# A change to a kernel

A Trainium2 kernel in Tile. Each change is traced through the code before it is run; then its result is given, and at the end why.

## The inputs

From the reference program:

~~~python
D_MODEL = 1024
BATCH = 1
SEQ = 512
DEPTH = 2
DEEPNORM_ALPHA = (2 * DEPTH) ** 0.25
DEEPNORM_BETA = (8 * DEPTH) ** -0.25
LN_EPS = 1e-5
RMS_EPS = 1e-6
NUM_BUCKETS = 32
REL_MAX_DIST = 2048
REL_HEADS = 4
GDN_HEADS = 6
GDN_DK = 128
GDN_DV = 128
GDN_CONV = 4
GDN_CHUNK = 64
GDN_QK = GDN_HEADS * GDN_DK
GDN_V = GDN_HEADS * GDN_DV
SWA_CONFIGS = ((128, 1), (512, 4), (2048, 16))
SWA_GROUPS = len(SWA_CONFIGS)
SWA_HEADS = 4
SWA_HEAD_DIM = 64
SWA_BLOCK = 128
SWA_QKV = SWA_GROUPS * SWA_HEADS * SWA_HEAD_DIM
SWA_OUT = SWA_HEADS * SWA_HEAD_DIM
DIFF_HEADS = 4
DIFF_HEAD_DIM = 64
DIFF_QK = DIFF_HEADS * 2 * DIFF_HEAD_DIM
DIFF_V = DIFF_HEADS * 2 * DIFF_HEAD_DIM
Q_BLOCK = 128
GLA_HEADS = 4
GLA_DK = 64
GLA_DV = 128
GLA_GATE_RANK = 16
GLA_GATE_TAU = 16.0
GLA_CHUNK = 64
GLA_QK = GLA_HEADS * GLA_DK
GLA_V = GLA_HEADS * GLA_DV
D_FF = 2816
FFN_CONV = 3
EVEN_SIZES = (GDN_QK, GDN_QK, GDN_V, GDN_V, GDN_HEADS, GDN_HEADS, SWA_QKV, SWA_QKV, SWA_QKV)
~~~

The reference program's inputs, by name, type and shape:

~~~text
x: float32 [1, 512, 1024]
rel_bias: float32 [32, 4]
w_in_even: float32 [1, 1024, 5388]
gdn_conv_w: float32 [1, 4, 2304]
gdn_a_log: float32 [1, 6]
gdn_dt_bias: float32 [1, 6]
gdn_norm_w: float32 [1, 128]
w_out_even: float32 [1, 1024, 1024]
w_in_odd: float32 [1, 1024, 3088]
diff_lambda: float32 [1, 4, 64]
diff_norm_w: float32 [1, 128]
gla_w_gate: float32 [1, 16, 256]
gla_b_gate: float32 [1, 256]
gla_norm_w: float32 [1, 128]
w_out_odd: float32 [1, 1024, 1024]
ffn_w_up: float32 [2, 1024, 5632]
ffn_conv_w: float32 [2, 3, 5632]
ffn_conv_b: float32 [2, 5632]
ffn_w_down: float32 [2, 2816, 1024]
ln_g: float32 [2, 2, 1024]
ln_b: float32 [2, 2, 1024]
~~~

## The kernel

This version passes the check below. Parts that the changes do not touch are left out, as marked.

~~~python
import math
from contextlib import ExitStack
import numpy as np
import concourse.bass as bass
import concourse.tile as tile
from concourse import mybir
F32 = mybir.dt.float32
F32R = mybir.dt.float32r
I32 = mybir.dt.int32
AF = mybir.ActivationFunctionType
ALU = mybir.AluOpType
AX = mybir.AxisListType
PSUM = bass.MemoryType.PSUM
P = 128
S = 512
# ... lines 16 to 58 left out
U_GG = U_D0 + 22
U_GLA = U_GG + 1
# ... lines 61 to 68 left out
ODD_SEQ = "0D12G3abcd"
# ... lines 70 to 72 left out
LEAD = 3
# ... lines 74 to 82 left out
EVEN = dict(hop=500.0, burst=900, slack=300.0, serial=True, turn=350, tables=False, urge=2, ahead=2, mean=6000, gates=5000,
            taken=500, lse=3000)
ODD = dict(hop=400.0, burst=1e9, slack=300.0, serial=False, turn=150, tables=False, urge=2, ahead=2, taken=500)
# ... lines 86 to 127 left out
class Scratch:
# ... lines 129 to 132 left out
    def room(self, own=False):
        return sum(isinstance(i, int) or not own for i in self.free)
    def get(self, name, own=False):
        n = next(j for j, i in enumerate(self.free) if isinstance(i, int) or not own)
        i = self.free.pop(n)
        if isinstance(i, int):
            x = self.pool.tile([P, S], F32, name=self.t.nm(name), tag=f"x{i}", bufs=1)
        else:
            x = i[1][:, i[0], :]
        self.of[id(x)] = (i, x)
        return x
    def put(self, *xs):
        for x in xs:
            self.free.append(self.of.pop(id(x))[0])
class Trunk:
# ... lines 148 to 158 left out
    def setup(self):
# ... lines 160 to 193 left out
        self.V, self.A = Eng(self, "DVE", nc.vector), Eng(self, "ACT", nc.scalar)
        self.G, self.T = Eng(self, "POOL", nc.gpsimd), Eng(self, "PE", nc.tensor)
        self.enter(EVEN)
        for what, a, e in START:
            if what == "x":
                hi, lo = self.xh[:, a, :], self.xl[:, a, :]
                nc.scalar.copy(out=hi, in_=self.h[:, a, :])
                nc.vector.tensor_tensor(out=lo, in0=self.h[:, a, :], in1=hi.bitcast(F32), op=ALU.subtract)
            else:
                u, w = first[what]
                self.split(u, *w, nc.scalar, nc.vector, slice(a * P, e * P))
# ... lines 205 to 211 left out
    def run(self, chain, prio=1):
        c = Chain(chain, self.clk["PE"], prio)
        self.chains.append(c)
        self.poll(self.burst)
        return c
# ... lines 217 to 226 left out
        last, before = None, t0
# ... lines 228 to 263 left out
    def until(self, ok):
        if not ok():
            self.poll()
        while not ok():
            self.step()
# ... lines 269 to 272 left out
    def fetch(self, u):
# ... lines 274 to 276 left out
        self.A.copy(out=wh, in_=raw)
        on_pool = u in POOL_SPLIT
        yield 0, "POOL" if on_pool else "DVE"
        (self.G if on_pool else self.V).tensor_tensor(out=wl, in0=raw, in1=wh.bitcast(F32), op=ALU.subtract)
        self.pre[u] = (wh, wl)
    def ask(self, u):
        if u not in self.pre and u not in self.asked:
            self.asked[u] = self.run(self.fetch(u), 2)
    def tile_of(self, u, ahead):
# ... lines 286 to 290 left out
        self.until(lambda: u in self.pre)
        w = self.pre.pop(u)
        ps = self.dps()
# ... lines 294 to 300 left out
    def by_token(self, us, n, chunk, ahead, take):
# ... lines 302 to 305 left out
        for i, u in enumerate(us):
# ... lines 307 to 311 left out
            self.until(lambda: u in self.pre)
# ... lines 313 to 341 left out
    def bias_table(self):
        X, V, G, A, T = self.X, self.V, self.G, self.A, self.T
        yield BIAS_AT
        while X.room() < 12 or X.room(True) < 5:
            yield None
        tiles = [X.get("rb", True), X.get("rp", True)]
        rb, hi, lo = tiles[0][0:33, 0:4], tiles[1][0:33, 0:4], tiles[1][0:33, 4:8]
        G.memset(rb, NEG)
        G.dma_start(rb[0:32, :], self.relb)
        hi, lo = hi.bitcast(F32R), lo.bitcast(F32R)
        tab = self.tc.dram_tile([4, L_TAB], F32, name="tab")
        parts = []
        for a in range(0, L_TAB, S):
# ... lines 355 to 358 left out
            parts.append((a, n, oh, tb))
        yield 4000
        A.copy(out=hi, in_=rb)
        V.tensor_tensor(out=lo, in0=rb, in1=hi.bitcast(F32), op=ALU.subtract)
        yield 0
        for a, n, oh, tb in parts:
            ps = self.sps("ptab")
            oh = oh.bitcast(F32R)
            T.matmul(ps[0:4, :n], lhsT=hi, rhs=oh, start=True, stop=False)
            T.matmul(ps[0:4, :n], lhsT=lo, rhs=oh, start=False, stop=True)
# ... lines 369 to 383 left out
    def unit(self, u, pool=None):
        nc = self.nc
        if u in self.asked:
            self.until(lambda: u in self.pre)
# ... lines 388 to 396 left out
        nc.tensor.matmul(ps, lhsT=wh, rhs=ah, start=first, stop=False)
        nc.tensor.matmul(ps, lhsT=wh, rhs=al, start=False, stop=False)
        nc.tensor.matmul(ps, lhsT=wl, rhs=ah, start=False, stop=last)
    def split(self, u, raw, wh, wl, A, V, w=slice(0, KD * P)):
        if u in NARROW:
            raw, lo = (x[:, w].rearrange("p (k n) -> p k n", n=P) for x in (raw, wh))
            hi = lo[:, :, 0:64]
            raw, lo = raw[:, :, 0:64], lo[:, :, 64:P]
        else:
            raw, hi, lo = raw[:, w], wh[:, w], wl[:, w]
        A.copy(out=hi, in_=raw)
        V.tensor_tensor(out=lo, in0=raw, in1=hi.bitcast(F32), op=ALU.subtract)
# ... lines 409 to 418 left out
    def sps(self, n="ps"):
# ... lines 420 to 440 left out
    def add_norm(self, gemm, idx, nxt, nh):
        nc, tc = self.nc, self.tc
        h, last, pin = self.h, not nxt, tc.keep_in_program_order
        V, G, A = nc.vector, nc.gpsimd, nc.scalar
        with tc.tile_pool(name=f"ln{idx}", bufs=1, reuse_waits="tile") as lp:
# ... lines 446 to 448 left out
            def square(ft, a, e):
                q = lp.tile([P, S], F32, name=self.nm("sq"), tag="sq", bufs=2)
# ... lines 451 to 458 left out
            def parts(x):
                hi, lo = (lp.tile([P, S], F32R, name=self.nm(i), tag="sq", bufs=2) for i in ("hi", "lo"))
                A.copy(out=hi, in_=x)
                V.tensor_tensor(out=lo, in0=x, in1=hi.bitcast(F32), op=ALU.subtract)
                return hi, lo
# ... lines 464 to 472 left out
            p1, p2 = parts(s1)
            def pilot():
# ... lines 475 to 477 left out
                A.copy(out=pil, in_=pp)
                self.logexp()
                for ft in range(4, 8):
                    V.scalar_tensor_tensor(out=h[:, ft, :], in0=h[:, ft, :], scalar=ALPHA, in1=pil,
                                           op0=ALU.mult, op1=ALU.subtract)
                for ft in range(4):
                    G.tensor_tensor(out=h[:, ft, :], in0=h[:, ft, :], in1=pil, op=ALU.subtract)
# ... lines 485 to 494 left out
            def rest(a, e, mid=None):
# ... lines 496 to 501 left out
            def stats(a, e):
# ... lines 503 to 510 left out
                V.tensor_tensor(out=rs, in0=sd, in1=rs, op=ALU.subtract)
# ... lines 512 to 514 left out
            def norm(a, e, mean, sd):
                def centre(ft):
                    V.tensor_tensor(out=h[:, ft, a:e], in0=h[:, ft, a:e], in1=mean, op=ALU.subtract)
                for ft in range(AHEAD):
                    centre(ft)
                for ft in range(8):
# ... lines 521 to 530 left out
                    if not last:
                        G.tensor_tensor(out=self.xl[:, ft, a:e], in0=hs, in1=xh.bitcast(F32), op=ALU.subtract)
# ... lines 533 to 541 left out
            rest(0, HS)
            rest(HS, S, first)
# ... lines 544 to 548 left out
    def mixed(self, o, order):
        nc = self.nc
        for k in order:
            nc.scalar.copy(out=self.xh[:, k, :], in_=o[k])
            nc.vector.tensor_tensor(out=self.xl[:, k, :], in0=o[k], in1=self.xh[:, k, :].bitcast(F32), op=ALU.subtract)
# ... lines 554 to 565 left out
    def ffn(self, layer, nxt):
        nc, tc = self.nc, self.tc
        V, G, A = nc.vector, nc.gpsimd, nc.scalar
        u0, d0 = (U_F0, U_D0) if layer == 0 else (U_F1, U_D1)
        with tc.tile_pool(name=f"ff{layer}", bufs=1) as fp:
# ... lines 571 to 573 left out
            for n, ps in enumerate(self.stream(range(u0, u0 + 2 * NF))):
# ... lines 575 to 587 left out
                else:
                    V.scalar_tensor_tensor(out=y, in0=y, scalar=b, in1=gate, op0=ALU.add, op1=ALU.mult)
                    A.copy(out=ah[:, f, :], in_=y)
                    G.tensor_tensor(out=al[:, f, :], in0=y, in1=ah[:, f, :].bitcast(F32), op=ALU.subtract)
# ... lines 592 to 607 left out
    def even(self):
        nc, tc = self.nc, self.tc
        V, A = self.V, self.A
        o = {}
        mp = tc.alloc_tile_pool(name="even", bufs=1, reuse_waits="tile")
        X = self.X = Scratch(self, mp, 43, self.h)
# ... lines 614 to 629 left out
            return range(U_Z + i, U_Z + i + 1)
        units = [U_AB] + [u for x in seq for u in of(x)]
        def tile_of(u):
            return self.tile_of(u, units[units.index(u) + 1 :][: self.plan["ahead"]])
        self.run(self.bias_chain(bg), 2)
        wa, wb = (self.pre.pop(u) for u in units[:2])
        pa, pb = self.dps(), self.dps()
        for k in range(KD + 1):
            if k < KD:
                self.narrow(pa, wa, k, self.xh[:, k, :], self.xl[:, k, :])
            if k:
                self.mm3(pb, wb, k - 1, self.xh[:, k - 1, :], self.xl[:, k - 1, :], k == 1, k == KD)
        self.clk["PE"] += 1067 * KD
        self.run(self.gates(pa, g, t1))
        heads = {}
        def lane(hds):
            for hd in hds:
                while len(heads.get(hd, ())) < 3 or "dt" not in g or X.room() < HEAD_ROOM:
                    yield None
                yield from self.gdn_head(hd, *heads[hd], g, o, t1)
        def conv(ps, y, tile_i, q, tiles):
            A.activation(out=y, in_=ps, func=AF.Copy, scale=self.p("gconv", tile_i * 4 + 3))
            for sft in (1, 2, 3):
                yield 0, "DVE"
                V.scalar_tensor_tensor(out=y[:, sft:], in0=ps[:, : S - sft], scalar=self.p("gconv", tile_i * 4 + 3 - sft),
                                       in1=y[:, sft:], op0=ALU.mult, op1=ALU.add)
            while "dt" not in g:
                yield None
            yield 0, "ACT"
            A.activation(out=q, in_=y, func=AF.Silu)
            X.put(y)
            yield self.plan["taken"]
            tiles.append(q)
        for i in range(LANES):
            self.run(lane(range(i, GH, LANES)))
        self.run(self.gdn_out(g, o))
        taken = [[], []]
        vts = [[], [], []]
        def pairs():
            for pair in range(2):
                yield from self.swa_pair(pair, taken[pair], vts, bg, o, mp, t1)
        self.run(pairs())
        def take(ps, x, d, out):
            A.copy(out=x.rearrange("p (r s) -> p r s", r=d), in_=ps.rearrange("p (s r) -> p r s", r=d))
            yield self.plan["taken"]
            out.append(x)
        def zgate(hd, ps, zs):
            A.activation(out=zs, in_=ps, func=AF.Silu)
            while "out" not in g:
                yield None
            yield 0, "DVE"
            V.tensor_tensor(out=o[hd], in0=o[hd], in1=zs, op=ALU.mult)
            X.put(zs)
        def keep_in(ps, x, out):
            A.copy(out=x, in_=ps)
            yield self.plan["taken"]
            out.append(x)
        def values(i, u):
            def chunk(x, c):
                return x.rearrange("p (s r) -> p r s", r=4)[:, c, :] if i else x[:, c * P : (c + 1) * P]
            def take_(b, ps):
                self.until(lambda: X.room() >= 1)
                self.run(keep_in(ps, X.get("vt"), vts[i]), 2)
            self.by_token(range(u, u + 2), HS, chunk, units[units.index(u) + 2 :], take_)
        for x in seq:
            u, i = of(x)[0], int(x[1])
            if x[0] == "h":
                heads[i] = []
                for j, off in enumerate((6, 0, 12)):
                    ps = pb if u + j == units[1] else tile_of(u + j)
                    self.until(lambda: X.room() >= TILE_ROOM)
                    self.run(conv(ps, X.get("cv"), off + i, X.get("qkv"), heads[i]), 2)
            elif x[0] == "q":
# ... lines 703 to 711 stand in the diff
                    self.run(take(ps, X.get("sq"), 4 if int(x[2]) else 1, taken[i]), 2)
            elif x[0] == "v":
                values(i, u)
            else:
                ps = tile_of(u)
                self.until(lambda: X.room() >= 1)
                self.run(zgate(i, ps, X.get("zs")), 2)
        self.drain()
        self.mixed(o, EVEN_ORDER)
        mp.release()
        for k in range(KD):
            nc.sync.dma_start(self.h[:, k, :], self.xt[:, k, :])
        self.out_proj(U_OE, EVEN_ORDER, 0, range(U_F0, U_F0 + 3))
    def bias_chain(self, bg):
        yield from self.bias_table()
        self.toeplitz(bg[0], O_G0, 256)
        self.toeplitz(bg[1], O_G1, P)
        self.toeplitz(bg[2], O_G2, P)
    def gates(self, ps, g, t1):
        nc, tc, X = self.nc, self.tc, self.X
        V, A, T = self.V, self.A, self.T
        R = 38
        z, t, gb, eg = X.get("z"), X.get("t"), X.get("gb"), X.get("eg")
        self.logexp()
        A.copy(out=z[0:R, :], in_=ps[64 : 64 + R, :])
        V.tensor_tensor(out=z[0:R, :], in0=ps[0:R, :], in1=z[0:R, :], op=ALU.add)
        A.activation(out=z[0:R, :], in_=z[0:R, :], func=AF.Identity, scale=self.p("gsc")[0:R], bias=self.p("gbi")[0:R])
        A.activation(out=t[0:R, :], in_=z[0:R, :], func=AF.Abs)
        A.activation(out=t[0:R, :], in_=t[0:R, :], func=AF.Exp, scale=-1.0)
        A.activation(out=t[0:R, :], in_=t[0:R, :], func=AF.Ln, bias=self.one[0:R])
        V.scalar_tensor_tensor(out=t[0:R, :], in0=z[0:R, :], scalar=0.0, in1=t[0:R, :], op0=ALU.max, op1=ALU.add)
        A.activation(out=gb[0:R, :], in_=t[0:R, :], func=AF.Exp, scale=-1.0)
        al = t1("al", 1, 1)
        A.activation(out=al[32:R], in_=self.p("alog")[32:R], func=AF.Exp)
        V.tensor_scalar(out=t[32:R, :], in0=t[32:R, :], scalar1=al[32:R], scalar2=-1.0, op0=ALU.mult, op1=ALU.mult)
        V.tensor_tensor_scan(out=gb[32:R, :], data0=self.c("scan")[32:R], data1=t[32:R, :], initial=0.0,
                             op0=ALU.mult, op1=ALU.add)
        gd = tc.dram_tile([GH, S], F32, name="gd")
        nc.scalar.dma_start(gd, gb[32:R, :])
        ge = tc.dram_tile([GH, S], F32, name="ge")
        A.activation(out=eg[32:R, :], in_=gb[32:R, :], func=AF.Exp)
        nc.scalar.dma_start(ge, eg[32:R, :])
        yield self.plan["gates"]
        pg = self.sps("pg")
        for c in range(NCH):
            T.transpose(out=pg[:, c * R : (c + 1) * R], in_=gb[0:R, c * P : (c + 1) * P], identity=self.ident[0:R, 0:R])
        gc = t1("gc", NCH * R, 1)
        A.copy(out=gc, in_=pg[:, : NCH * R])
        gcv = gc.rearrange("p (c r) -> p r c", r=R)
        egn = t1("egn", GH * NCH, 1)
        ekd = t1("ekd", GH * NCH, 1)
        egnv = egn.rearrange("p (h c) -> p h c", c=NCH)
        ekdv = ekd.rearrange("p (h c) -> p h c", c=NCH)
        A.activation(out=egnv, in_=gcv[:, 32:R, :], func=AF.Exp)
        V.tensor_scalar(out=egn, in0=egn, scalar1=-1.0, scalar2=None, op0=ALU.mult)
        X.put(z, t, gb, eg)
        dts, gams = [], []
        for hd in range(GH):
            gams.append(X.get("gam"))
            nc.scalar.dma_start(gams[hd], bass.AP(tensor=gd.tensor, offset=gd.offset + hd * S, ap=[[0, P], [1, S]]))
        yield 0
        for hd in range(GH):
            gam = gams[hd]
            V.tensor_tensor(out=ekdv[:, hd, :], in0=gam.rearrange("p (c t) -> p c t", t=P)[:, :, P - 1],
                            in1=gcv[:, 32 + hd, :], op=ALU.subtract)
            dt = X.get("dt")
            for c in range(NCH):
                V.scalar_tensor_tensor(out=dt[:, c * P : (c + 1) * P], in0=gam[:, c * P : (c + 1) * P],
                                       scalar=gcv[:, 32 + hd, c : c + 1], in1=self.c("maskT"),
                                       op0=ALU.subtract, op1=ALU.add)
            A.activation(out=dt, in_=dt, func=AF.Exp)
            X.put(gam)
            dts.append(dt)
            yield FREE
        A.activation(out=ekd, in_=ekd, func=AF.Exp)
        g.update(dt=dts, ge=ge, gcv=gcv, egnv=egnv, ekdv=ekdv)
    def gdn_head(self, hd, kt, qt, vt, g, o, t1):
        nc, X = self.nc, self.X
        V, G, A, T = self.V, self.G, self.A, self.T
# ... lines 791 to 806 left out
        A.copy(out=ktm, in_=pk)
# ... lines 808 to 820 left out
        V.tensor_tensor(out=at, in0=pqk, in1=dt, op=ALU.mult)
        yield FREE
        tt, y, u = col("tt"), col("yy"), col("uu")
        V.tensor_scalar(out=tt, in0=ss, scalar1=RMS_EPS, scalar2=None, op0=ALU.add)
        yield from self.rsqrt(tt, y, u)
        acol, rt = col("acol"), col("rt")
        V.tensor_tensor(out=acol, in0=y, in1=y, op=ALU.mult)
        V.tensor_tensor(out=acol, in0=acol, in1=gcv[:, hd, :], op=ALU.mult)
        V.tensor_tensor(out=rt, in0=tt, in1=y, op=ALU.mult)
# ... lines 830 to 835 left out
        four = [slice(32 * b, 32 * b + 32) for b in range(4)]
# ... lines 837 to 850 left out
        V.tensor_tensor(out=xt, in0=xt, in1=mb("i32"), op=ALU.add)
        V.transpose(out=xx[:, P : 2 * P], in_=xx[:, 0:P])
# ... lines 853 to 863 left out
        A.activation(out=dt, in_=qt, func=AF.Square, scale=0.128)
# ... lines 865 to 870 left out
        for l in range(4):
            py = part(self.sps("py"), 0, 32)
# ... lines 873 to 882 left out
            V.tensor_tensor(out=xt, in0=xt, in1=pz, op=ALU.subtract)
            V.transpose(out=xx[:, P : 2 * P], in_=xx[:, 0:P])
            yield 0
        py = part(self.sps("py"), 0, 32)
# ... lines 887 to 890 left out
        V.tensor_copy(out=ym[four[1]], in_=py[four[1]])
        A.copy(out=ym[four[3]], in_=py[four[3]])
        for b in range(4):
            (G.tensor_copy if b % 2 else A.copy)(out=dg(xf3, b, b), in_=xt[four[b]])
# ... lines 895 to 897 left out
        ps = self.sps("pz")
# ... lines 899 to 903 left out
        V.tensor_scalar(out=x64[four[1], :, 0:32], in0=pw[four[1]], scalar1=-1.0, scalar2=None, op0=ALU.mult)
        V.tensor_scalar(out=dg(xf3, 2, 3), in0=pz[four[2]], scalar1=-1.0, scalar2=None, op0=ALU.mult)
        A.activation(out=dg(xf3, 0, 1), in_=pz[four[0]], func=AF.Copy, scale=-1.0)
        yield 0
        py = part(self.sps("py"), 0, 64)
# ... lines 909 to 911 left out
        V.tensor_copy(out=y64, in_=py[64:128])
# ... lines 913 to 916 left out
        V.tensor_scalar(out=xf3[0:64, :, 64:128], in0=pz[0:64], scalar1=-1.0, scalar2=None, op0=ALU.mult)
        X.put(xx, x6)
        yield 0
        while X.room() < 3 or not X.room(True):
            yield None
        o[hd] = X.get("o", True)
        de, sq = X.get("de"), X.get("sq")
        st = None
        for c in range(NCH):
# ... lines 926 to 945 left out
            A.copy(out=ch(o[hd], c), in_=po)
            A.activation(out=ch(sq, c), in_=po, func=AF.Square)
            st = sn
            yield 0
        G.tensor_tensor(out=sq, in0=sq, in1=dt, op=ALU.add)
        X.put(xf, vp, kt, kd, de, at, qe)
        while X.room(True) < 2:
            yield None
        hi, lo = X.get("hi", True), X.get("lo", True)
        A.copy(out=hi.bitcast(F32R), in_=sq)
        G.tensor_tensor(out=lo.bitcast(F32R), in0=sq, in1=hi, op=ALU.subtract)
        X.put(sq)
        self.chains.append(Chain(self.gdn_mean(hd, hi, lo, g), self.clk["POOL"] + self.plan["mean"], 2))
    def rsqrt(self, x, y, u):
        V = self.V
        V.tensor_scalar(out=u.bitcast(I32), in0=x.bitcast(I32), scalar1=1, scalar2=None, op0=ALU.arith_shift_right)
        V.tensor_scalar(out=y.bitcast(I32), in0=u.bitcast(I32), scalar1=-1, scalar2=0x5F3759DF, op0=ALU.mult, op1=ALU.add)
        for _ in range(3):
            yield 0
            V.scalar_tensor_tensor(out=u, in0=y, scalar=-0.5, in1=y, op0=ALU.mult, op1=ALU.mult)
            V.tensor_tensor(out=u, in0=u, in1=x, op=ALU.mult)
            V.scalar_tensor_tensor(out=y, in0=u, scalar=1.5, in1=y, op0=ALU.add, op1=ALU.mult)
    def gdn_mean(self, hd, sq, lo, g):
        T = self.T
        pm = self.sps("pm")
        T.matmul(pm, lhsT=self.onesP, rhs=sq.bitcast(F32R), start=True, stop=False)
        T.matmul(pm, lhsT=self.onesP, rhs=lo.bitcast(F32R), start=False, stop=True)
        self.A.copy(out=g["dt"][hd], in_=pm)
        self.X.put(sq, lo)
        g.setdefault("done", []).append(hd)
        yield FREE
    def gdn_out(self, g, o):
        A, V = self.A, self.V
        while len(g.get("done", ())) < GH:
            yield None
        eps, ms = self.gdneps, g["dt"]
        V.tensor_copy(out=eps, in_=ms[g["done"][-1]][:, 0:1])
        V.memset(eps, 1.28e-4 * RMS_EPS)
        self.logexp()
        for hd in range(GH):
            A.activation(out=ms[hd], in_=ms[hd], func=AF.Ln, bias=eps)
        for hd in range(GH):
            A.activation(out=ms[hd], in_=ms[hd], func=AF.Exp, scale=-0.5)
        for hd in range(GH):
            yield FREE
            ms = g["dt"][hd]
            V.scalar_tensor_tensor(out=o[hd], in0=o[hd], scalar=self.p("gnorm"), in1=ms,
                                   op0=ALU.mult, op1=ALU.mult)
            self.X.put(ms)
        g["out"] = True
    def swa_pair(self, pair, taken, vts, bg, o, mp, t1):
        X = self.X
        V, G, A, T = self.V, self.G, self.A, self.T
        def perm(x):
            return x.rearrange("p (s r) -> p r s", r=4)
        def v2(x):
            return x.rearrange("p (r s) -> p r s", r=4)
        mx = t1("mx", 24, 2)
        sc = {}
        held = []
        for g in range(3):
            while len(taken) < 2 * g + 2 or X.room() < 5 or not self.bias:
                yield None
            q, k = taken[2 * g : 2 * g + 2]
            for hh in range(2):
                r = slice(64 * hh, 64 * hh + 64)
                hd = 2 * pair + hh
                tiles = []
                for n in range(NCH):
                    w = 256 if g == 0 and n > 0 else P
                    if n == 0 or (g == 0 and n == 2):
                        x = X.get("sc")
                        held.append(x)
                        off = 0
                    dst = x[:, off : off + w]
                    off += w
                    bias = bg[0][:, hd, 256 - w : 256] if g == 0 else bg[g][:, hd, :]
                    k0 = n * P + P - w
                    ps = self.sps("sps")
                    if g == 0:
                        m = max(0, 256 - w)
                        self.scores(ps[:, : w + m], q, k, hh, slice(n * P, (n + 1) * P), slice(k0, k0 + w + m))
                    else:
                        T.matmul(ps[:, :w], lhsT=q[r, n * P : (n + 1) * P], rhs=k[r, k0 : k0 + w], start=True, stop=True)
                    ci = hh * 12 + g * NCH + n
                    V.tensor_tensor_reduce(out=dst, in0=ps[:, :w], in1=bias, scale=0.125, scalar=-3e38,
                                           op0=ALU.add, op1=ALU.max, accum_out=mx[:, ci : ci + 1])
# ... lines 1033 to 1039 stand in the diff
            tr = t1("tr", P, 2)
            V.tensor_copy(out=tr[0:24, :], in_=pr[0:24, 0:P])
            for hh in range(2):
                G.dma_start(rw[hh : hh + 1, :], tr[12 * hh : 12 * hh + 12, :])
            yield 2500
        def combine(rw, op, out):
            V.tensor_tensor(out=rw[0:2, S : 2 * S], in0=rw[0:2, S : 2 * S], in1=rw[0:2, 2 * S : 3 * S], op=op)
            V.tensor_tensor(out=perm(out[0:2, :]), in0=perm(rw[0:2, 0:S]), in1=v2(rw[0:2, S : 2 * S]), op=op)
        yield 0
        rw = mp.tile([2, 3 * S], F32, name=self.nm("rw"), tag="rw", bufs=1)
        yield from rows(mx, rw)
        mrow = X.get("mrow")
        combine(rw, ALU.max, mrow)
        yield 0
        pm = self.sps("pmx")
        for g in range(3):
            for n in range(NCH):
                src = perm(mrow[0:2, :])[:, n, :] if g else mrow[0:2, n * P : (n + 1) * P]
                T.transpose(out=pm[:, (g * NCH + n) * 2 : (g * NCH + n) * 2 + 2], in_=src, identity=self.ident[0:2, 0:2])
        X.put(mrow)
        nm = t1("negm", 24, 2)
        V.tensor_scalar(out=nm, in0=pm[:, 0:24], scalar1=-1.0, scalar2=None, op0=ALU.mult)
        ls = t1("ls", 24, 2)
        for g in range(3):
            for hh in range(2):
                for n in range(NCH):
                    ci = (g * NCH + n) * 2 + hh
                    li = hh * 12 + g * NCH + n
                    dst, k0, w = sc[g, hh][n]
                    A.activation(out=dst, in_=dst, func=AF.Exp, bias=nm[:, ci : ci + 1], accum_out=ls[:, li : li + 1])
                yield 0 if g == 0 and hh == 1 else FREE
        po = self.sps("po")
        for g in range(3):
            while len(vts[g]) < 2:
                yield None
            pts = {}
            temps = []
            for hh in range(2):
                blocks = [(n, k0 // P + i, dst[:, i * P : (i + 1) * P]) for n in range(NCH)
                          for dst, k0, w in (sc[g, hh][n],) for i in range(w // P)]
                for a in range(0, len(blocks), 4):
                    while X.room() < 1:
                        yield None
                    pt = self.sps("pt")
                    part = blocks[a : a + 4]
                    for i, (n, kb, src) in enumerate(part):
                        T.transpose(out=pt[:, i * P : (i + 1) * P], in_=src, identity=self.ident)
                    tt = X.get("pt")
                    temps.append(tt)
                    w = len(part) * P
                    (A.copy if hh else V.tensor_copy)(out=tt[:, :w], in_=pt[:, :w])
                    for i, (n, kb, src) in enumerate(part):
                        pts.setdefault((hh, n), []).append((kb, tt[:, i * P : (i + 1) * P]))
                    yield FREE
            yield 0
            for n in range(NCH):
                for i in range(len(pts[0, n])):
                    for hh in range(2):
                        r = slice(64 * hh, 64 * hh + 64)
                        kb, src = pts[hh, n][i]
                        if g == 0:
                            dst = po[r, n * P : (n + 1) * P]
                        else:
                            dst = perm(po)[r, n, :]
                        f = kb % 2 * HS + P * pair + 64 * hh
                        T.matmul(dst, lhsT=vts[g][kb // 2][:, f : f + 64], rhs=src,
                                 start=(g == 0 and n == 0 and i == 0), stop=(g == 2 and n == NCH - 1))
                yield FREE
            X.put(*temps)
        X.put(*held)
        if pair:
            X.put(*(x for v in vts for x in v))
        rw = mp.tile([2, 3 * S], F32, name=self.nm("rw"), tag="rw", bufs=1)
        yield from rows(ls, rw)
        lrow = X.get("lrow")
        combine(rw, ALU.add, lrow)
        A.activation(out=lrow[0:2, :], in_=lrow[0:2, :], func=AF.Ln)
        A.activation(out=lrow[0:2, :], in_=lrow[0:2, :], func=AF.Exp, scale=-1.0)
        yield self.plan["lse"]
        pr = self.sps("prd")
        T.matmul(pr, lhsT=self.c("sel")[0:2], rhs=lrow[0:2, :], start=True, stop=True)
        X.put(lrow)
        while X.room() < 2 or not X.room(True):
            yield None
        rd = X.get("rd")
        A.copy(out=rd, in_=pr)
        o[6 + pair] = X.get("o", True)
        V.tensor_tensor(out=o[6 + pair], in0=po, in1=rd, op=ALU.mult)
        X.put(rd)
        yield FREE
    def odd(self):
        nc, tc = self.nc, self.tc
        V, A = self.V, self.A
        o = {}
        mp = tc.alloc_tile_pool(name="odd", bufs=1, reuse_waits="tile")
        X = self.X = Scratch(self, mp, 42)
# ... lines 1136 to 1143 left out
        V.tensor_scalar(out=wgs, in0=self.c("scan", 0, 256)[0:80], scalar1=0.0, scalar2=None, op0=ALU.mult)
        for i in (0, 32):
            A.copy(out=wgs[i : i + 16], in_=wg)
        V.tensor_tensor(out=wgs[64:80], in0=wg, in1=wgs[0:16].bitcast(F32), op=ALU.subtract)
        lp = t1("lp", 256, 1)
        nc.scalar.dma_start(lp, bass.AP(tensor=self.lamp.tensor, offset=self.lamp.offset, ap=[[0, P], [1, 256]]))
        self.toeplitz(bd, O_DIFF, S)
        l4 = lp.rearrange("p (a d) -> p a d", d=64)
        l2 = t1("l2", 4, 1)
        prod = t1("prod", 128, 1)
        prod2 = prod.rearrange("p (a d) -> p a d", d=64)
        V.tensor_tensor(out=prod2, in0=l4[:, 0:4:2, :], in1=l4[:, 1:4:2, :], op=ALU.mult)
        V.tensor_reduce(out=l2[:, 0:2], in_=prod2, op=ALU.add, axis=AX.X)
        A.activation(out=l2[:, 0:2], in_=l2[:, 0:2], func=AF.Exp)
        V.tensor_tensor(out=l2[:, 2:3], in0=l2[:, 0:1], in1=l2[:, 1:2], op=ALU.subtract)
        neglam = t1("neglam", 1, 1)
        V.tensor_scalar(out=neglam, in0=l2[:, 2:3], scalar1=LAM_INIT, scalar2=-1.0, op0=ALU.add, op1=ALU.mult)
        dnw = t1("dnw", 1, 1)
        V.tensor_scalar(out=dnw, in0=self.p("dnorm"), scalar1=1.0 - LAM_INIT, scalar2=None, op0=ALU.mult)
        ngb = t1("ngb", 2, 1)
        V.tensor_scalar(out=ngb, in0=self.p("glab", 0, 2), scalar1=-1.0, scalar2=None, op0=ALU.mult)
        units = [U_GG + i for i in range(LEAD)]
        lead = dict(zip(units, self.lead(units)))
        self.enter(ODD)
        seq = {"G": range(U_GLA + 4, U_GLA + 8), "D": range(U_DIF, U_DIF + 4)}
        for i in range(4):
            seq["0123"[i]] = range(U_DIF + 4 + 2 * i, U_DIF + 6 + 2 * i)
            seq["abcd"[i]] = range(U_R + i, U_R + i + 1)
        rest = list(range(U_GG + LEAD, U_GLA + 4)) + [u for x in ODD_SEQ for u in seq[x]]
        def tile_of(u):
            return self.tile_of(u, rest[rest.index(u) + 1 :][: self.plan["ahead"]])
        cs, qk, vts, done = [], [], {}, []
        self.run(self.gla_gates(lead[U_GG], wgs, ngb, cs))
        def keep_in(ps, x, out, scale=None):
            if scale is None:
                A.copy(out=x, in_=ps)
            else:
                A.activation(out=x, in_=ps, func=AF.Copy, scale=scale)
            out.append(x)
            yield FREE
        for i in range(4):
            u = U_GLA + i
            ps = lead[u] if u in lead else tile_of(u)
            self.run(keep_in(ps, X.get("gqk"), qk, None if i % 2 else 0.125))
            if i % 2:
                self.run(self.gla_pair(i // 2, cs, qk, vts, gm, o, t1, done))
        def values(u, key):
            vts[key] = []
            def take(c, ps):
                self.until(lambda: X.room() >= 1)
                self.run(keep_in(ps, X.get("vt"), vts[key]))
            self.by_token(range(u, u + 4), S, lambda x, c: x[:, c * P : (c + 1) * P],
                          rest[rest.index(u) + 4 :], take)
        heads = {}
        def diffs():
            for hd in range(4):
                while len(heads.get(hd, ())) < 2 or len(vts.get("D", ())) < NCH or X.room() < 6:
                    yield None
                yield from self.diff_head(hd, *heads[hd], vts["D"], bd, neglam, dnw, o, t1)
            X.put(*vts["D"])
        self.run(diffs())
        def gate(i, ps, x):
            A.activation(out=x, in_=ps, func=AF.Silu)
            while i not in done:
                yield None
            yield 0, "DVE"
            V.tensor_tensor(out=o[4 + i], in0=o[4 + i], in1=x, op=ALU.mult)
            X.put(x)
        for x in ODD_SEQ:
            u = seq[x][0]
            if x in "GD":
                values(u, x)
            elif x in "0123":
                hd = heads[int(x)] = []
                ps = tile_of(u)
# ... lines 1219 to 1226 stand in the diff
                self.run(gate("abcd".index(x), ps, X.get("rs")), 2)
        self.drain()
        self.mixed(o, ODD_ORDER)
        mp.release()
        self.out_proj(U_OO, ODD_ORDER, 2, range(U_F1, U_F1 + 3))
    def gla_gates(self, ps, wg, ngb, cs):
        X = self.X
        V, A, T = self.V, self.A, self.T
        gd, gx = X.get("gd"), X.get("gx", True)
        gs = gx.bitcast(F32R)
        V.tensor_scalar(out=gs[0:80, :], in0=self.c("scan")[0:80], scalar1=0.0, scalar2=None, op0=ALU.mult)
        A.copy(out=gd[0:16, :], in_=ps[64:80, :])
        V.tensor_tensor(out=gd[0:16, :], in0=ps[0:16, :], in1=gd[0:16, :], op=ALU.add)
        A.copy(out=gs[0:16, :], in_=gd[0:16, :])
        V.tensor_tensor(out=gs[32:48, :], in0=gd[0:16, :], in1=gx[0:16, :], op=ALU.subtract)
        A.copy(out=gs[64:80, :], in_=gd[0:16, :])
        yield 0
        for pr in range(2):
            py = self.sps("gate")
            T.matmul(py, lhsT=wg[:, pr * P : (pr + 1) * P], rhs=gs[0:80, :], start=True, stop=True)
            z, t = X.get("z"), X.get("t")
            A.activation(out=z, in_=py, func=AF.Identity, scale=-1.0, bias=ngb[:, pr : pr + 1])
            A.activation(out=t, in_=z, func=AF.Abs)
            A.activation(out=t, in_=t, func=AF.Exp, scale=-1.0)
            A.activation(out=t, in_=t, func=AF.Ln, bias=self.one)
            V.scalar_tensor_tensor(out=t, in0=z, scalar=0.0, in1=t, op0=ALU.max, op1=ALU.add)
            c = X.get("cs")
            V.tensor_tensor_scan(out=c, data0=self.c("scan"), data1=t, initial=0.0, op0=ALU.mult, op1=ALU.add)
            cs.append(c)
            X.put(z, t)
            yield FREE
        X.put(gd, gx)
    def gla_pair(self, pr, cs, qk, vts, gm, o, t1, done):
        X = self.X
        V, G, A, T = self.V, self.G, self.A, self.T
        rr = (slice(0, 64), slice(64, 128))
        def ch(x, n):
            return x[:, n * P : (n + 1) * P]
        def v3(x):
            return x.rearrange("p (c t) -> p c t", t=P)
        while len(cs) <= pr or len(qk) < 2 * pr + 2 or X.room() < 8:
            yield None
        c = cs[pr]
        q, k = qk[2 * pr : 2 * pr + 2]
        dgt = X.get("dg")
        dg = dgt.rearrange("p (c b n) -> p c b n", b=2, n=64)
        ats = [X.get("ga"), X.get("ga")]
        for hh in range(2):
            G.memset(v3(ats[hh])[64:128, :, 0:64], 0.0)
        def factors(l):
            s = 1 << (l - 1)
            nb = S // (2 * s)
            e, qq, kk = X.get("e"), X.get("qq"), X.get("kk")
            cv = c.rearrange("p (m t) -> p m t", t=2 * s)
            ref = cv[:, :, s - 1 : s].to_broadcast([P, nb, 2 * s])
            V.tensor_tensor(out=e.rearrange("p (m t) -> p m t", t=2 * s), in0=cv, in1=ref, op=ALU.subtract)
            A.activation(out=e, in_=e, func=AF.Abs)
            A.activation(out=e, in_=e, func=AF.Exp, scale=-1.0 / 16)
            yield 0
            V.tensor_tensor(out=qq, in0=q, in1=e, op=ALU.mult)
            G.tensor_tensor(out=kk, in0=k, in1=e, op=ALU.mult)
            X.put(e)
            return qq, kk
        own = t1("own", 8, 2)
        V.tensor_tensor(out=own, in0=q[:, 63::64], in1=k[:, 63::64], op=ALU.mult)
        nxt = yield from factors(1)
        for l in range(1, 8):
            qq, kk = nxt
            if l < 7:
                while X.room() < 3:
                    yield None
                nxt = yield from factors(l + 1)
            pa = self.sps("pa")
# ... lines 1300 to 1316 left out
            else:
# ... lines 1318 to 1323 left out
                for hh in range(2):
                    A.copy(out=v3(ats[hh])[0:64, :, 64:128], in_=pa3[rr[hh]])
                    for b in range(2):
                        A.copy(out=v3(ats[hh])[rr[b], :, 64 * b : 64 * b + 64], in_=dg[rr[hh], :, b, :])
                X.put(qq, kk, dgt)
                yield FREE
        while X.room() < 3:
            yield None
        e = X.get("e0")
        A.activation(out=e, in_=c, func=AF.Exp, scale=-1.0 / 16)
# ... lines 1334 to 1337 left out
        V.tensor_tensor(out=v3(c), in0=v3(c), in1=v3(c)[:, :, P - 1 : P].to_broadcast([P, NCH, P]), op=ALU.subtract)
        A.activation(out=c, in_=c, func=AF.Exp, scale=1.0 / 16)
        V.tensor_tensor(out=k, in0=c, in1=k, op=ALU.mult)
# ... lines 1341 to 1346 left out
        A.copy(out=kt[:, : 3 * P], in_=pk[:, : 3 * P])
# ... lines 1348 to 1359 left out
        for n in range(NCH - 1):
            s_ = t1("gs", P, 6)
            if n == 0:
                A.copy(out=s_, in_=ch(pt, 0))
            else:
                V.scalar_tensor_tensor(out=s_, in0=sts[-1], scalar=gl[:, n : n + 1], in1=ch(pt, n),
                                       op0=ALU.mult, op1=ALU.add)
            sts.append(s_)
        yield 0
        for hh in range(2):
            po = self.sps("po")
            for n in range(NCH):
                if n:
                    T.matmul(ch(po, n), lhsT=qe[rr[hh], n * P : (n + 1) * P], rhs=sts[n][rr[hh]], start=True, stop=False)
                T.matmul(ch(po, n), lhsT=ch(ats[hh], n), rhs=ch(vt[n], 2 * pr + hh), start=(n == 0), stop=True)
            ss = t1("gss", NCH, 4)
            for n in range(NCH):
                A.activation(out=ch(ats[hh], n), in_=ch(po, n), func=AF.Square, accum_out=ss[:, n : n + 1])
            yield 0
            yield from self.norm_out(po, ss, o, 4 + 2 * pr + hh, self.p("lnorm"), t1)
            done.append(2 * pr + hh)
        X.put(qe, *ats)
        if len(done) == 4:
            X.put(*vt)
    def diff_head(self, hd, q, k, vt, bd, neglam, dnw, o, t1):
        X = self.X
        V, A, T = self.V, self.A, self.T
        def ch(x, n):
            return x[:, n * P : (n + 1) * P]
        ob, ss = X.get("ob"), t1("dss", NCH, 2)
        ready = []
        def scores(qb):
            w = P * (qb + 1)
            off = S - w
            pr = []
            mx, ls = t1("dmx", 2, 4), t1("dls", 2, 4)
            for cc in range(2):
                ps = self.sps("dsc")
                n = max(w, 256)
                self.scores(ps[:, :n], q, k, cc, slice(qb * P, (qb + 1) * P), slice(0, n))
                x = X.get("dx")
                V.tensor_tensor_reduce(out=x[:, :w], in0=ps[:, :w], in1=bd[:, hd, off:S], scale=0.125, scalar=-3e38,
                                       op0=ALU.add, op1=ALU.max, accum_out=mx[:, cc : cc + 1])
                pr.append(x)
                yield FREE
            V.tensor_scalar(out=mx, in0=mx, scalar1=-1.0, scalar2=None, op0=ALU.mult)
            for cc in range(2):
                A.activation(out=pr[cc][:, :w], in_=pr[cc][:, :w], func=AF.Exp, bias=mx[:, cc : cc + 1],
                             accum_out=ls[:, cc : cc + 1])
            V.reciprocal(out=ls, in_=ls)
            V.tensor_scalar(out=ls[:, 1:2], in0=ls[:, 1:2], scalar1=neglam, scalar2=None, op0=ALU.mult)
            V.tensor_scalar(out=pr[1][:, :w], in0=pr[1][:, :w], scalar1=ls[:, 1:2], scalar2=None, op0=ALU.mult)
            V.scalar_tensor_tensor(out=pr[0][:, :w], in0=pr[0][:, :w], scalar=ls[:, 0:1], in1=pr[1][:, :w],
                                   op0=ALU.mult, op1=ALU.add)
            X.put(pr[1])
            ready.append(pr[0])
        def values(qb):
            w = P * (qb + 1)
            pt = self.sps("dpt")
            for kb in range(qb + 1):
                T.transpose(out=ch(pt, kb), in_=ch(ready[qb], kb), identity=self.ident)
            at = X.get("dat")
            A.copy(out=at[:, :w], in_=pt[:, :w])
            X.put(ready[qb])
            yield 0
            po = self.sps("dpo")
            for kb in range(qb + 1):
                T.matmul(po[:, 0:P], lhsT=ch(at, kb), rhs=ch(vt[kb], hd), start=(kb == 0), stop=(kb == qb))
            V.tensor_copy(out=ch(ob, qb), in_=po[:, 0:P])
            A.activation(out=at[:, 0:P], in_=po[:, 0:P], func=AF.Square, accum_out=ss[:, qb : qb + 1])
            X.put(at)
            yield FREE
        yield from scores(0)
        for qb in range(NCH):
            while X.room() < 4:
                yield None
            if qb < NCH - 1:
# ... lines 1437 to 1443 stand in the diff
        r = (slice(0, 64), slice(64, 128))
        for c in range(2):
            hi = x[c].bitcast(F32R)
            self.A.copy(out=hi[r[c]], in_=ps[r[c]])
            self.V.tensor_tensor(out=hi[r[1 - c]], in0=ps[r[c]], in1=x[c][r[c]], op=ALU.subtract)
        yield self.plan["taken"]
        out.append(x)
# ... lines 1451 to 1466 stand in the diff
        rs, u = (t1(f"n{i}", NCH, 4) for i in "yu")
        yield from self.rsqrt(ss, rs, u)
        while X.room() < 1:
            yield None
        y = X.get("on")
        for n in range(NCH):
            c = slice(n * P, (n + 1) * P)
            V.tensor_scalar(out=y[:, c], in0=po[:, c], scalar1=rs[:, n : n + 1], scalar2=None, op0=ALU.mult)
        yield 0
        pt = self.sps("ont")
        for n in range(NCH):
            c = slice(n * P, (n + 1) * P)
            self.T.transpose(out=pt[:, c], in_=y[:, c], identity=self.ident)
        X.put(y)
        o[i] = X.get("o")
        A.activation(out=o[i], in_=pt, func=AF.Copy, scale=w)
        yield FREE
def build(tc, ins, out):
    with ExitStack() as ctx:
        t = Trunk(tc, ctx, out=out, **ins)
        t.setup()
        t.even()
        t.ffn(0, range(U_GG, U_GG + LEAD))
        t.odd()
        t.ffn(1, ())
def _buckets(dist):
    d = np.maximum(dist, 1).astype(np.float32)
    large = 16 + (np.log(d / np.float32(16)) / np.float32(math.log(2048 / 16)) * np.float32(16)).astype(np.int32)
    return np.where(dist < 16, dist, np.minimum(large, 31))
def _onehot():
    rows = np.full(L_TAB, 32, np.int64)
    def put(off, n, dist, ok):
        x = np.arange(n)
        d = dist(x)
        rows[off : off + n] = np.where((d >= 0) & ok(d), _buckets(np.maximum(d, 0)), 32)
    put(O_DIFF, L_DIFF, lambda x: 511 - x, lambda d: d >= 0)
    rows_g0 = 255 - np.arange(L_G0)
    rows[O_G0 : O_G0 + L_G0] = np.where((rows_g0 >= 0) & (rows_g0 <= 128), _buckets(np.maximum(rows_g0, 0)), 32)
    d1 = 127 - np.arange(L_G1)
    rows[O_G1 : O_G1 + L_G1] = np.where(d1 >= 0, _buckets(np.maximum(4 * d1, 0)), 32)
    d2 = 127 - np.arange(L_G2)
    rows[O_G2 : O_G2 + L_G2] = np.where((d2 >= 0) & (d2 % 4 == 0), _buckets(np.maximum(4 * d2, 0)), 32)
    m = np.zeros((33, L_TAB), np.float32)
    m[rows, np.arange(L_TAB)] = 1.0
    return m
def _constants():
    c = np.zeros((P, _NCC), np.float32)
    def put(name, a):
        o, w = _CCOLS[name]
        c[: a.shape[0], o : o + w] = a
    i = np.arange(P)
    put("ident", np.eye(P))
    put("maskT", np.where(i[None, :] >= i[:, None], 0.0, NEG))
    k, n = (i % 32)[:, None], np.arange(32)[None, :]
    put("nm1", -((k % 2 == 0) & (n == k + 1)).astype(np.float32))
    put("i32", (k == n).astype(np.float32))
    put("lm", np.concatenate([((k // s % 2 == 1) & (n // s == k // s - 1)).astype(np.float32) for s in (2, 4, 8, 16)], 1))
    k, n = (i % 64)[:, None], np.arange(64)[None, :]
    put("scan", np.broadcast_to((np.arange(S) % P != 0).astype(np.float32), (P, S)))
    sel = np.zeros((2, P))
    sel[0, :64] = 1
    sel[1, 64:] = 1
    put("sel", sel)
    levels = []
    for l in range(6):
        s = 1 << l
        levels.append((n // s % 2 == 1) & (k // s == n // s - 1) | (n == k) & (k % (2 * s) == s - 1))
    own = np.zeros((P, P))
    own[:64, 63] = own[64:, 127] = 1
    od = np.concatenate([levels[0], own], 1).astype(np.float32)
    return c, np.ascontiguousarray(np.stack(levels[1:], 1).astype(np.int32)), od
def _params(a):
    m = np.zeros((P, _NP), np.float32)
    def put(name, x):
        o, w = _PCOLS[name]
        m[: x.shape[0], o : o + w] = x
# ... lines 1543 to 1647 left out
~~~

## The check

Each version is built for the chip and then run in the instruction-level simulator with its race detector on. The run must end, and the outputs must be finite and agree with the reference within bounds. A version can fail by a data race, a semaphore race, a deadlock, NaN or inf, wrong values, a read of memory that it has not written, or a refusal by the build. The simulator fills memory that was never written with NaN and refuses most reads of bytes that still belong to an earlier tile. Tile gives a tile its slot at its first write; tiles of one tag take their slots in the order in which the code first writes them, while other ready work may be reordered; a deadlock over slots is found when the kernel is built. The race detector takes semaphore waits and drains, with what follows from them, as order. Queue order serves between TensorE's matmuls and transposes, except in the row-tile case below; on another engine it does not order a compute instruction's write after an earlier compute instruction's read, whatever the distance. It also counts as data races, when nothing orders them, two engines on one PSUM bank and 32-partition quadrant, reads included; two matmuls from different row tiles of one tiling mode into one bank and quadrant; and two Pool instructions in which different Q7 cores both read or both write the same 16 partitions, the cores being counted from each operand's start partition. A wait on an engine's compute instruction covers its earlier compute instructions. Most reads of SBUF or PSUM bytes last written under another tensor's name are refused, padding included.

## Change 1, to the kernel above

~~~diff
--- before.py
+++ after.py
@@ -703,9 +703,9 @@
                 for j in range(2):
                     ps = tile_of(u + j)
                     if x[2] == "0":
-                        self.until(lambda: X.room() >= 3 and X.room(True) >= 3)
+                        self.until(lambda: X.room() >= 4 and X.room(True) >= 4)
                         parts = [X.get("sq", True), X.get("sq", True)]
-                        self.run(self.split_k(ps, parts, X.get("sq", True), taken[i]) if j else
+                        self.run(self.split_k(ps, parts, [X.get("sq", True), X.get("sq", True)], taken[i]) if j else
                                  self.split_q(ps, parts, taken[i]), 2)
                         continue
                     self.until(lambda: X.room() >= 1)
@@ -1033,7 +1033,7 @@
                     tiles.append((dst, k0, w))
                     yield FREE
                 sc[g, hh] = tiles
-            X.put(*(q + k[0] + [k[1]] if g == 0 else [q, k]))
+            X.put(*(q + k[0] + k[1] if g == 0 else [q, k]))
         def rows(cols, rw):
             pr = self.sps("rows")
             T.transpose(out=pr[0:24, 0:P], in_=cols, identity=self.ident)
@@ -1219,8 +1219,8 @@
                 self.until(lambda: X.room() >= 2)
                 self.run(self.split_q(ps, [X.get("dq"), X.get("dq")], hd))
                 ps = tile_of(u + 1)
-                self.until(lambda: X.room() >= 3)
-                self.run(self.split_k(ps, [X.get("dk"), X.get("dk")], X.get("dkl"), hd))
+                self.until(lambda: X.room() >= 4)
+                self.run(self.split_k(ps, [X.get("dk"), X.get("dk")], [X.get("dkl"), X.get("dkl")], hd))
             else:
                 ps = tile_of(u)
                 self.until(lambda: X.room() >= 1)
@@ -1437,7 +1437,7 @@
                 yield from scores(qb + 1)
             yield 0
             yield from values(qb)
-        X.put(*q, *k[0], k[1])
+        X.put(*q, *k[0], *k[1])
         yield from self.norm_out(ob, ss, o, hd, dnw, t1)
         X.put(ob)
     def split_q(self, ps, x, out):
@@ -1451,16 +1451,16 @@
     def split_k(self, ps, x, lo, out):
         r = (slice(0, 64), slice(64, 128))
         for c in range(2):
-            hi = x[c].bitcast(F32R)
-            self.A.copy(out=hi[r[c]], in_=ps[r[c]])
-            self.A.copy(out=hi[r[1 - c]], in_=ps[r[c]])
-            self.V.tensor_tensor(out=lo.bitcast(F32R)[r[c]], in0=ps[r[c]], in1=x[c][r[c]], op=ALU.subtract)
+            hi, rest = x[c].bitcast(F32R), lo[c].bitcast(F32R)
+            for i in (c, 1 - c):
+                self.A.copy(out=hi[r[i]], in_=ps[r[c]])
+                self.V.tensor_tensor(out=rest[r[i]], in0=ps[r[c]], in1=x[c][r[c]], op=ALU.subtract)
         yield self.plan["taken"]
         out.append((x, lo))
     def scores(self, ps, q, k, c, qs, ks):
-        q, kh, kl, r = q[c].bitcast(F32R)[:, qs], k[0][c].bitcast(F32R), k[1].bitcast(F32R), slice(64 * c, 64 * c + 64)
+        q, kh, kl = q[c].bitcast(F32R)[:, qs], k[0][c].bitcast(F32R), k[1][c].bitcast(F32R)
         self.T.matmul(ps, lhsT=q, rhs=kh[:, ks], start=True, stop=False)
-        self.T.matmul(ps, lhsT=q[r], rhs=kl[r, ks], start=False, stop=True)
+        self.T.matmul(ps, lhsT=q, rhs=kl[:, ks], start=False, stop=True)
     def norm_out(self, po, ss, o, i, w, t1):
         X, A, V = self.X, self.A, self.V
         V.tensor_scalar(out=ss, in0=ss, scalar1=1.0 / P, scalar2=RMS_EPS, op0=ALU.mult, op1=ALU.add)
~~~

### Trace

1. The hunks, in order.
- `even`, "q" branch with `x[2] == "0"`: the room test goes from 3 to 4, and `split_k` gets a list of two own scratch tiles for `lo` instead of one.
- `swa_pair`: the `X.put` for `g == 0` frees `q + k[0] + k[1]`.
- `odd`: the room test goes from 3 to 4, with two `dkl` tiles.
- `diff_head`: `X.put(*q, *k[0], *k[1])`.
- `split_k`: each `lo[c]` is written on both partition halves, so four DVE subtracts instead of two; the four ACT copies stay.
- `scores`: the second matmul contracts over 128 partitions, `q` against `k[1][c]`, instead of 64.

2. What `q[c]` holds. `split_q` writes `hi[r[c]]` from `ps[r[c]]` through an F32R view, and `hi[r[1 - c]]` as `ps[r[c]] - x[c][r[c]]`. So `x[0]` has q_hi of head-half 0 on partitions 0:64 and q_lo on 64:128; `x[1]` has q_hi on 64:128 and q_lo on 0:64. All 128 partitions and 512 columns are written, so the widened `lhsT=q` reads written bytes only.

3. `split_k` by hand, with `ps` of shape [128, 512].
- c=0, i=0: ACT writes `x[0][0:64]` from `ps[0:64]`; DVE writes `lo[0][0:64] = ps[0:64] - x[0][0:64]`.
- c=0, i=1: ACT writes `x[0][64:128]` from `ps[0:64]`; DVE writes `lo[0][64:128] = ps[0:64] - x[0][0:64]`.
- c=1, i=1: ACT writes `x[1][64:128]`; DVE writes `lo[1][64:128] = ps[64:128] - x[1][64:128]`.
- c=1, i=0: ACT writes `x[1][0:64]` from `ps[64:128]`; DVE writes `lo[1][0:64]` from the same two inputs.
Is `in1=x[c][r[c]]` written before its first read? The loop order `(c, 1 - c)` puts the copy into `hi[r[c]]` first on both trips of c. Both `lo` tiles end with 128 partitions written, each half holding k_lo of half c.

4. The arithmetic. The first matmul gives (q_hi + q_lo)·k_hi, since `kh` has k_hi on both halves. The old second matmul gave q_hi·k_lo. The new one gives q_hi·k_lo + q_lo·k_lo, since `kl` has k_lo on both halves. The sum is (q_hi + q_lo)·(k_hi + k_lo), the full product; the added term is the product of two rounding residues. Nothing is counted twice, so the values move toward the reference.

5. Legality of the new DVE operands. The Trainium skill, page "PSUM — Partial Sum Buffer", allows a VectorE instruction at most one tensor input from PSUM: `in0=ps` is the only one, `in1` is SBUF. With one SBUF input, the hang condition for two SBUF inputs in different quadrants cannot arise. On the trips i = 1 - c the output starts at partition 64 or 0 while both inputs start at the other. The inputs share a start partition, and this 64-partition shifted form with an F32R output is operand for operand the line in `split_q`, `out=hi[r[1 - c]], in0=ps[r[c]], in1=x[c][r[c]]`, which builds with these shapes. Starts 0 and 64 are quadrant boundaries.

6. PSUM bank sharing. ACT and DVE both read `ps[r[c]]`, the same bank and quadrants, now alternating A, V, A, V per c. Can the second ACT copy overlap the first DVE subtract? They have no SBUF dependence: the copy writes `x[c][r[1-c]]`, the subtract reads `x[c][r[c]]`. The old order was A, A, V, where the second copy and the subtract also had no data dependence, so the order there came from Tile's serialisation of two engines on one bank of a tile. That tracking covers each new pair as well, since all eight instructions address the same `ps` through normal traced calls with no critical section. It adds waits in trace order, A before V before A, which forms a chain and no cycle.

7. The matmul pair. `lhsT=q` is [128, 128]; `rhs=kl[:, ks]` is [128, n]. For `swa_pair`, n=0: w=128, m=128, `k0`=0, ks=0:256; n=1: w=256, `k0`=0, ks=0:256; n=3: `k0`=256, ks=256:512. For `diff_head`, qb=0: 0:256; qb=3: 0:512. All lie inside the 512 written columns. The flags stay `start=True` then `start=False` on the same columns. Both matmuls now use the full array at row 0, so no different row tiles write the bank, and the same page states that matmuls start and complete in program order.

8. Book-keeping of `X.put`. `put` pops `self.of[id(x)]`. `out.append((x, lo))` makes `k[0]` and `k[1]` both lists; `q` is the list from `split_q`. `q + k[0] + k[1]` is six tile objects, each returned by `get`, each put once; `*q, *k[0], *k[1]` is the same six. No tile leaks and none is freed twice. The put follows the last `scores` call in trace order, so a later tile of the same tag waits for those matmuls.

9. Why own tiles: in `even` the F32R-written tiles come with `True`, and both new `lo` tiles do, so they get integer slots `x{i}` and a name of their own. The test `X.room(True) >= 4` precedes exactly four gets for j=1, with no yield between, so `next(...)` in `get` finds a slot each time. In `odd`, `Scratch(self, mp, 42)` has no borrowed slices in its arguments, and `X.room() >= 4` precedes four gets.

10. SBUF space. The counts 43 and 42 are unchanged, each tag with `bufs=1`, so the ceiling is the same. At most a tag not drawn before could be drawn, at 2048 bytes a partition; `put` appends to the end and `get` takes from the front, so the slots rotate and are all used early. The total cannot be formed.

11. Can the build-time scheduler stall for room? In `odd` the main loop can run ahead of `diffs`, whose chain takes heads one at a time. Each waiting head now holds six tiles, not five. With order "0D12G3": head 0 holds 6, D holds 4, the GLA tiles hold `qk` 4, `cs` 2, and per pair `dgt`, two `ats` and up to two factor sets, about 7 to 8. Before D completes that is about 10 + 6 + 16 = 32 of 42, so head 0 sees its `X.room() < 6` test pass. Heads 1 and 2 add 12 only if the main loop outruns head 0; head 0 has then started and needs `X.room() >= 4` per block. The main loop itself stops below 4 or 2, and the GLA pairs free `qq, kk, dgt` without needing G. A tight spot is conceivable, but it takes both GLA pairs at peak and three heads live together. In `even` one extra own tile per pair is held until group 0's scores are traced, guarded by `X.room() < 5`; the GDN lanes release tiles independently. `seq`, `HEAD_ROOM`, `TILE_ROOM`, `step` and `poll` are left out, so the peak is not exact.

12. Changed timing shifts the trace order of chains, through two more DVE operations per `split_k`. Chains hand data over by flags and lists set after the writes are traced, such as `out.append` after `yield self.plan["taken"]`, or with no yield between the flag and the writes, so a reader is always traced after its writer. The rotation of `dps` and `sps` slots is left out. `split_k` traces all reads of `ps` before its first yield.

13. Weighing. No certain fault appears. The possible one is a stall over scratch room or PSUM slots under the shifted order, from steps 11 and 12. The riskiest new access is `rhs=kl[:, ks]` over all 128 partitions, closed by `for i in (c, 1 - c)` writing `rest[r[i]]` on both halves. The forecast is that the version passes.

Verdict before the run: it passes the check (chance of passing: 82 in 100).

### Result

The version passed the check. It also gave the right result on a Trainium2 chip.

## Why change 1 passed

A near version read memory that it had not written, or went out of bounds:

~~~text
RuntimeError: Attempt to read data for sbuf tensor sq303_2131 (id: 225) accessed memory that's potentially conflicting with
  - ktm248_1712 (line 139, 
~~~

From that version to this one:

~~~diff
--- before.py
+++ after.py
@@ -1453,5 +1453,5 @@
         for c in range(2):
             hi, rest = x[c].bitcast(F32R), lo[c].bitcast(F32R)
-            for i in range(2):
+            for i in (c, 1 - c):
                 self.A.copy(out=hi[r[i]], in_=ps[r[c]])
                 self.V.tensor_tensor(out=rest[r[i]], in0=ps[r[c]], in1=x[c][r[c]], op=ALU.subtract)
~~~

The change holds because every byte that the new subtracts and the widened matmul read is written earlier under the same tile's name. The tightest place is `in1=x[c][r[c]]` in `split_k`. The subtract always reads half `r[c]` of `x[c]`, and only the trip `i == c` writes that half. `for i in (c, 1 - c)` runs that trip first: order 0, 1 for c=0 and 1, 0 for c=1.

With `range(2)`, c=0 is unchanged. At c=1, i=0 the copy writes `x[1][0:64]` and the subtract reads `x[1][64:128]`, which is written one trip later. `X.get` hands out a new tile on a reused tag `x{i}`, so those bytes still belong to the slot's earlier tile. The message says so: a read of `sq303_2131` conflicts with `ktm248_1712`. The name `sq` fits `X.get("sq", True)` in `even`; the message names no instruction, but the two versions differ in the trip order alone, and that subtract is the only read which `range(2)` puts ahead of its write.

The order needed comes from the code; the refusal is the checker's rule. On a chip `lo[1][0:64]` would likely take stale data, which `rhs=kl[:, ks]` now reads (not run). Before the change both copies stood ahead of the single subtract, which protected the same read.

Both trips fill all 128 partitions of `lo[c]`, and the added term q_lo·k_lo completes the product.

The trace in hindsight. Step 3 decided it: it asked whether `in1=x[c][r[c]]` is written first and closed on `(c, 1 - c)`. One count is loose, not false: step 11, "two `ats` and up to two factor sets, about 7 to 8"; `dgt` 1, `ats` 2, the held `qq, kk` 2 and a new `e, qq, kk` 3 give 8 at the peak, so the sum 32 stands while the lower figure is not the peak. Step 11 also says that the main loop "stops below 4 or 2"; that is false for the value units and the gates, which wait only for `X.room() >= 1`. Step 13 ranked the matmul read as riskiest; the near run points at the subtract's input, closed by the same line. The pass settles the room stall of step 11 and the bank order of step 6. Steps 9, 10, 11 and 12 rested on left-out lines.

To carry over. When a read is moved inside a loop that writes a tile half by half, run each trip for every value of the outer index and check that the half being read was written on that trip or an earlier one. A fixed order such as `range(2)` can be right for c=0 and wrong for c=1.
